# Start of the second layer's projection: expert-row loads, first input-weight chunks and the first tile's norm reordered across SP, ACT and DVE

A Trainium2 kernel in raw Bass, reviewed for correctness before it was run.

## The reference

~~~python
import jax
import jax.numpy as jnp
from jax import lax
import numpy as np
D_MODEL = 1024
BATCH = 1
SEQ = 1024
DEPTH = 2
HEAD_DIM = 64
N_MIXERS = 4
HEADS_PER_MIXER = D_MODEL // (N_MIXERS * HEAD_DIM)
GROUP_WIDTH = HEADS_PER_MIXER * HEAD_DIM
MIX_WIDTH = N_MIXERS * GROUP_WIDTH
BLOCK = 128
NORM_EPS = 1e-6
MLA_Q_RANK = 192
MLA_KV_RANK = 128
MLA_NOPE = 32
MLA_ROPE = 32
MLA_V = HEAD_DIM
ROPE_BASE = 10000.0
DILATED_PAIRS = ((128, 1), (512, 4), (2048, 16))
DIL_ALIGN = BLOCK * 16
SWA_WINDOW = 128
SWA_KV_HEADS = 2
SWA_GROUP = HEADS_PER_MIXER // SWA_KV_HEADS
N_GROUPS = 4
EXPERTS_PER_GROUP = 8
N_EXPERTS = N_GROUPS * EXPERTS_PER_GROUP
TOP_K = 2
D_EXPERT = 256
EXPERT_BLOCK = 128
IN_SPLITS = (MLA_Q_RANK, MLA_KV_RANK, MLA_ROPE, 3 * GROUP_WIDTH, 3 * GROUP_WIDTH, HEADS_PER_MIXER, GROUP_WIDTH, 2 * SWA_KV_HEADS * HEAD_DIM)
IN_WIDTH = sum(IN_SPLITS)
kernel_name = 'hybrid_headgroup_mla_dilated_fox_swa_hmoe'
def rmsnorm(x, g):
    xf = x.astype(jnp.float32)
    y = xf * lax.rsqrt(jnp.mean(xf * xf, axis=-1, keepdims=True) + NORM_EPS)
    return (y * g.astype(jnp.float32)).astype(x.dtype)
def rope(x):
    S, dr = x.shape[1], x.shape[-1]
    inv = ROPE_BASE ** (-jnp.arange(0, dr, 2, dtype=jnp.float32) / dr)
    ang = jnp.arange(S, dtype=jnp.float32)[:, None] * inv[None, :]
    cos = jnp.cos(ang)[None, :, None, :]
    sin = jnp.sin(ang)[None, :, None, :]
    xf = x.astype(jnp.float32)
    x1, x2 = xf[..., : dr // 2], xf[..., dr // 2:]
    return jnp.concatenate([x1 * cos - x2 * sin, x2 * cos + x1 * sin], axis=-1).astype(x.dtype)
def alibi_slopes():
    n = 2 * HEADS_PER_MIXER
    s = 2.0 ** (-8.0 * jnp.arange(1, n + 1, dtype=jnp.float32) / n)
    return s[HEADS_PER_MIXER:], s[:HEADS_PER_MIXER]
def banded_attention(q, k, v, max_dist, unit, slopes, sink=None):
    b, L, hk, g, dh = q.shape
    nb = L // BLOCK
    qb = q.reshape(b, nb, BLOCK, hk, g, dh)
    def band(t):
        t = t.reshape(b, nb, BLOCK, hk, dh)
        prev = jnp.concatenate([jnp.zeros_like(t[:, :1]), t[:, :-1]], axis=1)
        return jnp.concatenate([prev, t], axis=2)
    kc, vc = band(k), band(v)
    s = jnp.einsum('bnqhgd,bnkhd->bnhgqk', qb, kc).astype(jnp.float32) * (dh ** -0.5)
    dist = jnp.arange(BLOCK)[:, None] + BLOCK - jnp.arange(2 * BLOCK)[None, :]
    kpos = jnp.arange(nb)[:, None] * BLOCK + jnp.arange(2 * BLOCK)[None, :] - BLOCK
    valid = ((dist >= 0) & (dist <= max_dist))[None] & (kpos >= 0)[:, None, :]
    s = s - slopes[:, :, None, None] * (dist * unit).astype(jnp.float32)
    s = jnp.where(valid[None, :, None, None], s, -jnp.inf)
    lse = jax.nn.logsumexp(s, axis=-1)
    if sink is not None:
        lse = jnp.logaddexp(lse, sink.astype(jnp.float32)[:, :, None])
    p = jnp.exp(s - lse[..., None]).astype(v.dtype)
    out = jnp.einsum('bnhgqk,bnkhd->bnqhgd', p, vc).reshape(b, L, hk, g, dh)
    lse = jnp.moveaxis(lse, -1, 2).reshape(b, L, hk, g)
    return out, lse
def causal_block_attention(q, k, v, cum=None):
    b, S, h, dk = q.shape
    nb = S // BLOCK
    kpos = jnp.arange(S)
    cum_t = None if cum is None else jnp.swapaxes(cum, 1, 2)
    def one_block(n):
        start = n * BLOCK
        qblk = lax.dynamic_slice_in_dim(q, start, BLOCK, axis=1)
        s = jnp.einsum('bqhd,bkhd->bhqk', qblk, k).astype(jnp.float32) * (dk ** -0.5)
        if cum_t is not None:
            cq = lax.dynamic_slice_in_dim(cum_t, start, BLOCK, axis=2)
            s = s + cq[..., None] - cum_t[:, :, None, :]
        qpos = start + jnp.arange(BLOCK)
        s = jnp.where(kpos[None, :] <= qpos[:, None], s, -jnp.inf)
        p = jax.nn.softmax(s, axis=-1).astype(v.dtype)
        return jnp.einsum('bhqk,bkhd->bqhd', p, v)
    out = lax.map(one_block, jnp.arange(nb))
    return jnp.moveaxis(out, 0, 1).reshape(b, S, h, v.shape[-1])
def dilated_attention(q, k, v, slopes):
    b, S, h, dh = q.shape
    Sp = -(-S // DIL_ALIGN) * DIL_ALIGN
    pad = ((0, 0), (0, Sp - S), (0, 0), (0, 0))
    q, k, v = (jnp.pad(t, pad) for t in (q, k, v))
    outs, lses = [], []
    for window, dil in DILATED_PAIRS:
        L = Sp // dil
        def fold(t):
            return t.reshape(b, L, dil, h, dh).transpose(0, 2, 1, 3, 4).reshape(b * dil, L, h, dh)
        o, lse = banded_attention(fold(q)[:, :, :, None], fold(k), fold(v), window // dil, dil, slopes[:, None])
        outs.append(o[:, :, :, 0].reshape(b, dil, L, h, dh).transpose(0, 2, 1, 3, 4).reshape(b, Sp, h, dh))
        lses.append(lse[..., 0].reshape(b, dil, L, h).transpose(0, 2, 1, 3).reshape(b, Sp, h))
    w = jax.nn.softmax(jnp.stack(lses), axis=0).astype(q.dtype)
    out = jnp.einsum('nbsh,nbshd->bshd', w, jnp.stack(outs))
    return out[:, :S]
def hierarchical_moe(xn, w_rg, b_rg, w_re, b_re, w1, w3, w2):
    b, S, d = xn.shape
    xt = xn.reshape(-1, d)
    T = xt.shape[0]
    g_prob = jax.nn.softmax((xt @ w_rg).astype(jnp.float32) + b_rg.astype(jnp.float32), axis=-1)
    g_sel = jnp.argmax(g_prob, axis=-1)
    p_g = jnp.max(g_prob, axis=-1)
    e_logit = ((xt @ w_re).astype(jnp.float32) + b_re.astype(jnp.float32)).reshape(T, N_GROUPS, EXPERTS_PER_GROUP)
    e_logit = jnp.take_along_axis(e_logit, g_sel[:, None, None], axis=1)[:, 0]
    top_p, top_i = lax.top_k(jax.nn.softmax(e_logit, axis=-1), TOP_K)
    gate = p_g[:, None] * top_p / jnp.sum(top_p, axis=-1, keepdims=True)
    expert = g_sel[:, None] * EXPERTS_PER_GROUP + top_i
    A = T * TOP_K
    flat_e = expert.reshape(-1)
    flat_tok = jnp.repeat(jnp.arange(T), TOP_K)
    flat_gate = gate.reshape(-1)
    order = jnp.argsort(flat_e)
    se = flat_e[order]
    counts = jnp.bincount(flat_e, length=N_EXPERTS)
    start = jnp.cumsum(counts) - counts
    padded = (counts + EXPERT_BLOCK - 1) // EXPERT_BLOCK * EXPERT_BLOCK
    pend = jnp.cumsum(padded)
    pstart = pend - padded
    dest = pstart[se] + jnp.arange(A) - start[se]
    nblk = -(-A // EXPERT_BLOCK) + N_EXPERTS
    P = nblk * EXPERT_BLOCK
    buf_tok = jnp.zeros((P,), jnp.int32).at[dest].set(flat_tok[order])
    buf_gate = jnp.zeros((P,), jnp.float32).at[dest].set(flat_gate[order])
    blk_e = jnp.minimum(jnp.searchsorted(pend, jnp.arange(nblk) * EXPERT_BLOCK, side='right'), N_EXPERTS - 1)
    xbuf = xt[buf_tok].reshape(nblk, EXPERT_BLOCK, d)
    def expert_block(args):
        xb, e = args
        hid = jax.nn.silu(xb @ w1[e]) * (xb @ w3[e])
        return hid @ w2[e]
    ybuf = lax.map(expert_block, (xbuf, blk_e)).reshape(P, d)
    y = jnp.zeros((T, d), xn.dtype).at[buf_tok].add(ybuf * buf_gate[:, None].astype(ybuf.dtype))
    return y.reshape(b, S, d)
def hybrid_layer(x, norm1_g, w_in, mla_gcq, mla_gckv, mla_wuq, mla_wukv, qk_gq, qk_gk, fox_bf, sink, w_o,
                 norm2_g, w_rg, b_rg, w_re, b_re, w1, w3, w2):
    b, S, _ = x.shape
    H, hd = HEADS_PER_MIXER, HEAD_DIM
    slopes_dil, slopes_swa = alibi_slopes()
    u = rmsnorm(x, norm1_g)
    proj = u @ w_in
    offs = [int(o) for o in np.cumsum(IN_SPLITS)[:-1]]
    cq, ckv, kr, pb, pc, fg, pdq, pdkv = jnp.split(proj, offs, axis=-1)
    qa = (rmsnorm(cq, mla_gcq) @ mla_wuq).reshape(b, S, H, MLA_NOPE + MLA_ROPE)
    kva = (rmsnorm(ckv, mla_gckv) @ mla_wukv).reshape(b, S, H, MLA_NOPE + MLA_V)
    ka = jnp.concatenate([kva[..., :MLA_NOPE], jnp.broadcast_to(kr[:, :, None, :], (b, S, H, MLA_ROPE))], axis=-1)
    va = kva[..., MLA_NOPE:]
    qa = rmsnorm(qa, qk_gq[0])
    ka = rmsnorm(ka, qk_gk[0])
    qa = jnp.concatenate([qa[..., :MLA_NOPE], rope(qa[..., MLA_NOPE:])], axis=-1)
    ka = jnp.concatenate([ka[..., :MLA_NOPE], rope(ka[..., MLA_NOPE:])], axis=-1)
    oa = causal_block_attention(qa, ka, va)
    pb = pb.reshape(b, S, 3, H, hd)
    ob = dilated_attention(rmsnorm(pb[:, :, 0], qk_gq[1]), rmsnorm(pb[:, :, 1], qk_gk[1]), pb[:, :, 2], slopes_dil)
    pc = pc.reshape(b, S, 3, H, hd)
    cum = jnp.cumsum(jax.nn.log_sigmoid(fg.astype(jnp.float32) + fox_bf.astype(jnp.float32)), axis=1)
    oc = causal_block_attention(rmsnorm(pc[:, :, 0], qk_gq[2]), rmsnorm(pc[:, :, 1], qk_gk[2]), pc[:, :, 2], cum)
    qd = rmsnorm(pdq.reshape(b, S, SWA_KV_HEADS, SWA_GROUP, hd), qk_gq[3])
    pdkv = pdkv.reshape(b, S, 2, SWA_KV_HEADS, hd)
    od, _ = banded_attention(qd, rmsnorm(pdkv[:, :, 0], qk_gk[3]), pdkv[:, :, 1], SWA_WINDOW - 1, 1,
                             slopes_swa.reshape(SWA_KV_HEADS, SWA_GROUP), sink.reshape(SWA_KV_HEADS, SWA_GROUP))
    mix = jnp.concatenate([oa.reshape(b, S, GROUP_WIDTH), ob.reshape(b, S, GROUP_WIDTH),
                           oc.reshape(b, S, GROUP_WIDTH), od.reshape(b, S, GROUP_WIDTH)], axis=-1)
    h = x + mix @ w_o
    return h + hierarchical_moe(rmsnorm(h, norm2_g), w_rg, b_rg, w_re, b_re, w1, w3, w2)
def setup_inputs(seed: int = 0) -> dict:
    key = jax.random.key(seed)
    ks = jax.random.split(key, 20)
    def nrm(k, shape, scale):
        return jax.random.normal(k, shape, jnp.float32) * scale
    def gain(k, shape):
        return 1.0 + 0.02 * jax.random.normal(k, shape, jnp.float32)
    H = HEADS_PER_MIXER
    return {
        'x': nrm(ks[0], (BATCH, SEQ, D_MODEL), 1.0),
        'norm1_g': gain(ks[1], (DEPTH, D_MODEL)),
        'w_in': nrm(ks[2], (DEPTH, D_MODEL, IN_WIDTH), D_MODEL ** -0.5),
        'mla_gcq': gain(ks[3], (DEPTH, MLA_Q_RANK)),
        'mla_gckv': gain(ks[4], (DEPTH, MLA_KV_RANK)),
        'mla_wuq': nrm(ks[5], (DEPTH, MLA_Q_RANK, H * (MLA_NOPE + MLA_ROPE)), MLA_Q_RANK ** -0.5),
        'mla_wukv': nrm(ks[6], (DEPTH, MLA_KV_RANK, H * (MLA_NOPE + MLA_V)), MLA_KV_RANK ** -0.5),
        'qk_gq': gain(ks[7], (DEPTH, N_MIXERS, HEAD_DIM)),
        'qk_gk': gain(ks[8], (DEPTH, N_MIXERS, HEAD_DIM)),
        'fox_bf': 2.0 + 0.5 * jax.random.normal(ks[9], (DEPTH, H), jnp.float32),
        'sink': nrm(ks[10], (DEPTH, H), 0.5),
        'w_o': nrm(ks[11], (DEPTH, MIX_WIDTH, D_MODEL), 0.5 * MIX_WIDTH ** -0.5),
        'norm2_g': gain(ks[12], (DEPTH, D_MODEL)),
        'w_rg': nrm(ks[13], (DEPTH, D_MODEL, N_GROUPS), D_MODEL ** -0.5),
        'b_rg': nrm(ks[14], (DEPTH, N_GROUPS), 0.01),
        'w_re': nrm(ks[15], (DEPTH, D_MODEL, N_EXPERTS), D_MODEL ** -0.5),
        'b_re': nrm(ks[16], (DEPTH, N_EXPERTS), 0.01),
        'w1': nrm(ks[17], (DEPTH, N_EXPERTS, D_MODEL, D_EXPERT), D_MODEL ** -0.5),
        'w3': nrm(ks[18], (DEPTH, N_EXPERTS, D_MODEL, D_EXPERT), D_MODEL ** -0.5),
        'w2': nrm(ks[19], (DEPTH, N_EXPERTS, D_EXPERT, D_MODEL), D_EXPERT ** -0.5),
    }
def reference(x, norm1_g, w_in, mla_gcq, mla_gckv, mla_wuq, mla_wukv, qk_gq, qk_gk, fox_bf, sink, w_o,
              norm2_g, w_rg, b_rg, w_re, b_re, w1, w3, w2):
    for l in range(DEPTH):
        x = hybrid_layer(x, norm1_g[l], w_in[l], mla_gcq[l], mla_gckv[l], mla_wuq[l], mla_wukv[l], qk_gq[l],
                         qk_gk[l], fox_bf[l], sink[l], w_o[l], norm2_g[l], w_rg[l], b_rg[l], w_re[l], b_re[l],
                         w1[l], w3[l], w2[l])
    return x
_drawn_inputs = setup_inputs
def setup_inputs(seed=0):
    import zlib
    import numpy as np
    out = dict(_drawn_inputs(seed))
    spreads = {}
    factors = {'norm1_g': 2.763,
     'mla_gcq': 6.918,
     'mla_gckv': 5.742,
     'qk_gq': 3.596,
     'qk_gk': 4.575,
     'sink': 8.0}
    for name, (base, spread) in spreads.items():
        noise = np.random.default_rng([zlib.crc32(name.encode()), seed]).standard_normal(out[name].shape)
        drawn = base * np.exp(spread * noise) if base else spread * noise
        out[name] = jnp.asarray(drawn.astype(out[name].dtype))
    for name, factor in factors.items():
        out[name] = (out[name] * factor).astype(out[name].dtype)
    return out
~~~

## The kernel before

This version passed the check below.

Parts that the change does not touch are left out, as marked.

~~~python
import itertools
from contextlib import ExitStack
import concourse.bass as bass
from concourse import mybir
ALU = mybir.AluOpType
ACT = mybir.ActivationFunctionType
AX = mybir.AxisListType
F32 = mybir.dt.float32
I32 = mybir.dt.int32
U32 = mybir.dt.uint32
P = 128
EPS = 1e-6
NEG = -1e30
HD = 64
HEADS = 4
MIXERS = 4
NQR, NKV, NROPE, NNOPE = 192, 128, 32, 32
GW = HEADS * HD
START_LOADS = 16
AHEAD_CHUNKS = (0, 1, 5)
CHUNKS = (352, 384, 384, 384, 388, 512)
AUG = HD + 2
EARLY = (8, 3, 2 * HEADS * HD, 2 * MIXERS, HEADS, HEADS)
BIG = 1e30
class Signal:
    def __init__(self, sem, per_pass):
        self.sem, self.per_pass = sem, per_pass
    def at(self, done, k):
        return done * self.per_pass + k
def trunk(nc, ins, consts, scratch, out):
    x_in = ins["x"]
    _, SEQ, D = x_in.shape
    L = ins["w_o"].shape[0]
    NT = SEQ // P
    KT = D // P
    E = ins["w1"].shape[1]
    F = ins["w1"].shape[3]
    NG = ins["w_rg"].shape[2]
    PER = E // NG
    R = NG + E
    W1D = sum(CHUNKS)
    coff = [sum(CHUNKS[:c]) for c in range(len(CHUNKS))]
    widths = (3 * GW, 3 * GW, 3 * GW, 2 * GW)
    pbase = [NT * sum(widths[:m]) for m in range(MIXERS)]
    out_f = out.rearrange("b s d -> (b s) d")
    x_f = x_in.rearrange("b s d -> (b s) d")
    h_dram, y_dram = scratch["h"], scratch["y"]
    ctx = ExitStack()
    with ctx:
        def sb(name, shape, dt=F32):
            return ctx.enter_context(nc.sbuf_tensor(name, shape, dt))
        def counted(name, per_pass):
            return Signal(ctx.enter_context(nc.semaphore(name)), per_pass)
# ... lines 54 to 56 left out
        bank_pairs = [ctx.enter_context(nc.psum_tensor(f"banks{b}", [P, 1024], F32)) for b in range(4)]
# ... lines 58 to 106 left out
        with nc.Block() as block:
            @block.sync
            def _(sp):
                sp.dma_start(r_tile[:, 2 * D:3 * D], ins["x_turned"][0]).then_inc(project_sems.ux[0].sem, 16)
                load_w_in(sp, s, project_sems, 0, (0,))
                sp.dma_start(r_tile[:, 0:D], x_f[0:P]).then_inc(project_sems.x[0].sem, 16)
                load_w_in(sp, s, project_sems, 0, (1,))
                sp.dma_start(fixed[:, :], consts["fixed"]).then_inc(start_loads.sem, 16)
# ... lines 115 to 118 left out
            def _(dve):
                nc.vector.memset(eps[:, :], EPS)
                nc.vector.memset(gain_qk[:, :], 1.0)
                nc.vector.memset(junk[:, :], 0.0).then_inc(start_sets.sem, 1)
        s.project_sems = project_sems
        s.D = D
# ... lines 125 to 186 left out
        with nc.Block() as block:
            @block.sync
            def _(sp):
                for w_in in project_sems.w_in:
                    sp.wait_ge(w_in.sem, 16 * L)
                sp.wait_ge(project_sems.small.sem, project_sems.small.at(L, 0))
class Shared:
    pass
# ... lines 195 to 205 left out
def load_late_tables(sp, s, g, layer):
    sp.dma_start(s.late_tab[:, :], s.ins["late_tables"][layer]).then_inc(g.late.sem, 16)
def load_w_in(sp, s, g, layer, chunks=range(len(CHUNKS))):
    for c in chunks:
        a, n = P * s.KT * s.coff[c], s.KT * CHUNKS[c]
        src = s.ins["w_in_chunks"][layer][a:a + P * n].rearrange("(p n) -> p n", p=P)
        sp.dma_start(w_in_flat(s, c), src).then_inc(g.w_in[c].sem, 16)
def project_signals(s):
    sig = s.counted
    NT = s.NT
# ... lines 216 to 228 left out
    g.mm = sig("projected", 6 * NT)
    g.mo = sig("projection_out", 7 * NT + 3)
    g.l_sq = sig("latent_squares_summed", 2 * NT)
    g.l_rt = sig("latent_root_taken", NT)
# ... lines 233 to 238 left out
    g.sq = sig("head_squares_ready", 4 * NT)
    g.red = sig("head_squares_summed", NT + 2)
    g.hrt = sig("head_roots_taken", NT + 2)
    g.hr = sig("head_scales_ready", NT + 2)
    g.sc = sig("heads_scaled", 4 * NT)
    g.wl = sig("expand_weights_loaded", 0)
    g.gq = sig("gain_tables_ready", 1)
    return g
def x_loads(s, layer, i):
    half = s.NT // 2
    if layer == 0:
        return 16 * (i + 1)
    return 16 * half + (layer - 1) * (64 + 80 * (half - 1)) + 64 + 80 * i
def y_places(s, t):
    pm = [s.r_proj[:, s.pbase[m]:s.pbase[m] + s.NT * s.widths[m]].rearrange("p (t n) -> p t n", t=s.NT)
          for m in range(4)]
    return [(0, 768, pm[0][:, t, 0:768]), (768, 1024, pm[3][:, t, 0:256]),
            (0, 768, pm[1][:, t, 0:768]), (768, 1024, pm[3][:, t, 256:512])]
def load_y(sp, s, g, t):
    for n, (a, b, place) in enumerate(y_places(s, t)):
        sp.dma_start(place, s.y_dram[(n // 2 * s.NT + t) * P:(n // 2 * s.NT + t + 1) * P, a:b]).then_inc(
            g.x[t % 2].sem, 16)
def project(nc, s, g, layer, block):
    P_, NT, KT = P, s.NT, s.KT
    D = s.D
    x_t = [s.r_tile[:, j * 1024:(j + 1) * 1024] for j in range(2)]
    uT = [s.r_tile[:, 2048 + j * 1024:2048 + (j + 1) * 1024].rearrange("p (k n) -> p k n", n=P) for j in range(2)]
    uT_flat = [s.r_tile[:, 2048 + j * 1024:2048 + (j + 1) * 1024] for j in range(2)]
    latT_flat = [s.r_tile[:, 4800 + j * 384:4800 + (j + 1) * 384] for j in range(2)]
    lat = [s.r_tile[:, 4096 + j * 352:4096 + (j + 1) * 352] for j in range(2)]
    latT = [s.r_tile[:, 4800 + j * 384:4800 + (j + 1) * 384].rearrange("p (k n) -> p k n", n=P) for j in range(2)]
    sqb = s.r_tile[:, 5568:5568 + 1920]
    rot = s.r_tile[:, 7488:7488 + 512].rearrange("p (a h c) -> p a h c", a=4, h=8)
    w_ch = [w_in_chunk(s, c) for c in range(6)]
    pm = [s.r_proj[:, s.pbase[m]:s.pbase[m] + NT * s.widths[m]].rearrange("p (t n) -> p t n", t=NT)
          for m in range(4)]
    s.pm = pm
    w_l = s.w_lat
    bk = s.banks
# ... lines 278 to 283 left out
    def blockfn(block):
        @block.sync
        def _(sp):
            def load_turned(t):
                sp.dma_start(uT_flat[t % 2], ins["x_turned"][t]).then_inc(g.ux[t % 2].sem, 16)
            if layer == 0:
                load_w_in(sp, s, g, 0, range(2, 4))
                load_turned(1)
                load_w_in(sp, s, g, 0, range(4, len(CHUNKS)))
                sp.dma_start(x_t[1], s.x_f[P:2 * P]).then_inc(g.x[1].sem, 16)
            else:
                for j in range(2):
                    sp.wait_ge(g.x[j].sem, x_loads(s, layer, 0))
                load_w_in(sp, s, g, layer, [c for c in range(len(CHUNKS)) if c not in AHEAD_CHUNKS])
            sp.dma_start(w_l[:, 0:GW], ins["mla_wuq"][layer][0:128]).then_inc(g.wl.sem, 16)
            sp.dma_start(w_l[0:64, GW:2 * GW], ins["mla_wuq"][layer][128:192]).then_inc(g.wl.sem, 16)
            sp.dma_start(w_l[:, 2 * GW:2 * GW + 384], ins["mla_wukv"][layer]).then_inc(g.wl.sem, 16)
            load_late_tables(sp, s, g, layer)
            for t in range(NT):
                j = t % 2
                if layer > 0:
                    sp.wait_ge(g.xa.sem, g.xa.at(layer - 1, 4 * (t + 1)))
                    sp.dma_start(s.out_f[t * P:(t + 1) * P], x_t[j]).then_inc(g.xs[j].sem, 16)
                if t + 2 < NT and layer == 0:
                    sp.wait_ge(g.x_sq.sem, g.x_sq.at(0, t + 1))
                    sp.dma_start(x_t[j], s.x_f[(t + 2) * P:(t + 3) * P]).then_inc(g.x[j].sem, 16)
                    sp.wait_ge(g.mm.sem, g.mm.at(0, 6 * (t + 1)))
                    load_turned(t + 2)
                elif t + 2 < NT:
                    sp.wait_ge(g.uT.sem, g.uT.at(layer, 2 * (t + 1)))
                    load_y(sp, s, g, t + 2)
                    sp.wait_ge(g.xs[j].sem, g.xs[j].at(layer - 1, 16 * (t // 2 + 1)))
                    sp.dma_start(x_t[j], s.h_dram[(t + 2) * P:(t + 3) * P]).then_inc(g.x[j].sem, 16)
        @block.tensor
        def _(pe):
            def transpose_x(i, j):
                wait_x(pe, i, j)
                xs = x_t[j].rearrange("p (q k) -> p k q", k=KT)
                for k in range(KT):
                    mm = pe.transpose(bk[3 + k // 4][:, (k % 4) * P:(k % 4 + 1) * P], xs[:, k, :], s.ident[:, :])
                mm.then_inc(g.xT.sem, 1)
            def tile(i, j, last):
                t = 2 * i + j
                def chunk(c):
# ... lines 328 to 337 left out
                    if n > 0:
                        pe.wait_ge(g.mo.sem, g.mo.at(layer, 14 * i + reads + 3))
                    for k in range(KT):
                        mm = pe.matmul(bk[b][:, 0:CHUNKS[c]], uT[j][:, k, :], w_ch[c][:, k, :],
# ... lines 342 to 349 left out
                if layer + t == 0:
                    pe.wait_ge(s.start_loads.sem, START_LOADS)
                pe.wait_ge(g.mo.sem, g.mo.at(layer, 7 * t + 4))
                for n, (a, b) in enumerate(((0, 128), (128, 192), (192, 320))):
                    mm = pe.transpose(bk[5][0:b - a, n * P:(n + 1) * P], lat[j][:, a:b], s.ident[:, :])
                mm.then_inc(g.lT.sem, 1)
# ... lines 356 to 368 left out
            else:
                pe.wait_ge(s.start_sets.sem, 1)
                zeros = bcast(s.junk[:, 0:1], [P, 512])
                for _ in range(4):
                    pe.matmul(bk[5][:, :], zeros[:, 0:P], zeros, start=True, stop=True)
            for i in range(NT // 2 - 1):
                tile(i, 0, False)
                tile(i, 1, False)
            tile(NT // 2 - 1, 0, False)
            tile(NT // 2 - 1, 1, True)
        @block.scalar
        def _(act):
            def square_x(i, j):
                t = 2 * i + j
                wait_x(act, i, j)
                nc.scalar.activation(x_t[j] if layer == 0 else uT_flat[j], x_t[j], ACT.Square, scale=D ** -0.5,
                                     accum_out=s.rx[:, j, 0:1]).then_inc(g.x_sq.sem, 1)
                act.wait_ge(g.x_sq.sem, g.x_sq.at(layer, t + 1))
                nc.scalar.activation(s.rx[:, j, 1:2], s.rx[:, j, 0:1], ACT.Sqrt,
                                     bias=s.eps[:, 0:1]).then_inc(g.x_rt.sem, 1)
            def head_roots(after, out, squares):
                act.wait_ge(g.red.sem, after)
                nc.scalar.activation(out, squares, ACT.Sqrt, scale=1.0 / HD,
                                     bias=s.eps[:, 0:1]).then_inc(g.hrt.sem, 1)
            def tile(i, j, last):
                t = 2 * i + j
                def evac(c):
                    n = 6 * j + c
# ... lines 397 to 401 left out
                    elif c < 3:
                        dst = pm[1][:, t, (c - 1) * 384:c * 384]
                    elif c < 5:
                        dst = pm[2][:, t, (c - 3) * 384:(c - 2) * 384]
                    else:
                        dst = pm[3][:, t, :]
                    if c == 4:
                        nc.scalar.activation(s.fg[:, t, :], bk[b][:, 384:388], ACT.Copy,
                                             scale=s.rx[:, j, 2:3]).then_inc(g.mo.sem, 1)
                    nc.scalar.activation(dst, bk[b][:, 0:(384 if c == 4 else CHUNKS[c])], ACT.Copy,
                                         scale=s.rx[:, j, 2:3]).then_inc(g.mo.sem, 1)
                evac(0)
                act.wait_ge(g.mo.sem, g.mo.at(layer, 7 * t + 4))
                nc.scalar.activation(latT_flat[j][:, 0:192], lat[j][:, 0:192], ACT.Square, scale=192 ** -0.5,
                                     accum_out=s.rl[:, j, 0, 0:1]).then_inc(g.l_sq.sem, 1)
                nc.scalar.activation(latT_flat[j][:, 192:320], lat[j][:, 192:320], ACT.Square, scale=128 ** -0.5,
                                     accum_out=s.rl[:, j, 0, 1:2]).then_inc(g.l_sq.sem, 1)
                act.wait_ge(g.l_sq.sem, g.l_sq.at(layer, 2 * t + 2))
                nc.scalar.activation(s.rl[:, j, 1, :], s.rl[:, j, 0, :], ACT.Sqrt,
                                     bias=s.eps[:, 0:1]).then_inc(g.l_rt.sem, 1)
                evac(1)
                if not last:
                    square_x(i + (j + 1) // 2, (j + 1) % 2)
                if t > 0:
                    head_roots(g.red.at(layer, t), s.rs[:, t - 1, :], s.ssq[:, t - 1, :])
                evac(2)
                evac(3)
                if last:
                    head_roots(g.red.at(layer, t + 1), s.rs[:, t, 8:16], s.ssq[:, t, 8:16])
                if layer + t == 0:
                    act.wait_ge(s.start_loads.sem, START_LOADS)
                act.wait_ge(g.small.sem, g.small.at(layer, g.small.per_pass))
                act.wait_ge(g.lT.sem, g.lT.at(layer, t + 1))
                for n in range(3):
                    q = 64 if n == 1 else P
                    nc.scalar.activation(latT[j][0:q, n, :], bk[5][0:q, n * P:(n + 1) * P], ACT.Copy,
                                         scale=s.gain_lat[0:q, n:n + 1]).then_inc(g.lo.sem, 1)
                evac(4)
                evac(5)
            nc.scalar.activation(s.junk[:, 1:2], s.eps[:, 0:1], ACT.Copy).then_inc(g.mo.sem, 3)
            square_x(0, 0)
            for i in range(NT // 2 - 1):
                tile(i, 0, False)
                tile(i, 1, False)
            tile(NT // 2 - 1, 0, False)
            tile(NT // 2 - 1, 1, True)
            def last_head_roots():
                head_roots(g.red.at(layer, NT + 1), s.rs[:, NT - 1, 16:30], s.ssq[:, NT - 1, 16:30])
                head_roots(g.red.at(layer, NT + 2), s.rs[:, NT - 1, 0:8], s.ssq[:, NT - 1, 0:8])
            s.last_head_roots = last_head_roots
        @block.vector
        def _(dve):
            dve.wait_ge(g.small.sem, g.small.at(layer, 16))
            nc.vector.memset(s.junk[:, 2:3], 0.0).then_inc(g.ao.sem, 1)
            def add_rows(i, j):
                t = 2 * i + j
                dve.wait_ge(g.x[j].sem, x_loads(s, layer, i))
                for n, (a, b, place) in enumerate(y_places(s, t)):
                    if n >= 2:
                        dve.wait_ge(g.xa.sem, g.xa.at(layer - 1, 4 * t + n - 1))
                    nc.vector.tensor_tensor(x_t[j][:, a:b], x_t[j][:, a:b], place, ALU.add).then_inc(g.xa.sem, 1)
            def evac_x(i, j):
                t = 2 * i + j
                def root():
                    dve.wait_ge(g.x_rt.sem, g.x_rt.at(layer, t + 1))
                    nc.vector.reciprocal(s.rx[:, j, 2:3], s.rx[:, j, 1:2]).then_inc(g.x_r.sem, 1)
                if layer > 0:
                    root()
                    dve.wait_ge(g.xT.sem, g.xT.at(layer - 1, t + 1))
                else:
                    dve.wait_ge(g.ux[j].sem, 16 * (i + 1))
                for half in range(2):
                    to = uT[j][:, 4 * half:4 * half + 4, :]
                    turned = bk[3 + half][:, :].rearrange("p (k n) -> p k n", k=4) if layer > 0 else to
                    nc.vector.tensor_tensor(
                        to, turned, bcast(s.gain1[:, 4 * half:4 * half + 4].unsqueeze(2), [P, 4, P]),
                        ALU.mult).then_inc(g.uT.sem, 1)
                if layer == 0:
                    root()
            def sum_squares(after, out, squares):
                dve.wait_ge(g.sq.sem, after)
                nc.vector.tensor_reduce(out, squares.rearrange("p (h c) -> p h c", c=HD), AX.X,
                                        ALU.add).then_inc(g.red.sem, 1)
            def head_scales(after, scales):
                dve.wait_ge(g.hrt.sem, after)
                nc.vector.reciprocal(scales, scales).then_inc(g.hr.sem, 1)
            def tile(i, j, last):
                t = 2 * i + j
                if not last:
                    evac_x(i + (j + 1) // 2, (j + 1) % 2)
                if layer > 0 and not (isinstance(i, int) and i == NT // 2 - 1):
                    add_rows(i + 1, j)
                if t > 0:
                    head_scales(g.hrt.at(layer, t), s.rs[:, t - 1, :])
                if last:
                    sum_squares(g.sq.at(layer, 4 * t + 1), s.ssq[:, t, 8:16], sqb[:, 512:1024])
                dve.wait_ge(g.l_rt.sem, g.l_rt.at(layer, t + 1))
                nc.vector.reciprocal(s.rl[:, j, 2, :], s.rl[:, j, 1, :]).then_inc(g.l_r.sem, 1)
                pa = pm[0][:, t, :]
                kva = bk[7][:, 0:384].rearrange("p (h c) -> p h c", h=HEADS)
                ka = pa[:, GW:2 * GW].rearrange("p (h c) -> p h c", h=HEADS)
# ... lines 503 to 511 left out
                                        ALU.mult).then_inc(g.ao.sem, 1)
                nc.vector.tensor_scalar(pa[:, 2 * GW:3 * GW].rearrange("p (h c) -> p h c", h=HEADS),
                                        kva[:, :, NNOPE:NNOPE + HD], s.rl[:, j, 2, 1:2], None,
                                        ALU.mult).then_inc(g.ao.sem, 1)
                nc.vector.tensor_tensor(ka[:, :, NNOPE:HD],
                                        bcast(lat[j][:, 320:352].unsqueeze(1), [P, HEADS, NROPE]),
                                        bcast(s.ones[:, 0:NROPE].unsqueeze(1), [P, HEADS, NROPE]),
                                        ALU.mult).then_inc(g.ao.sem, 1)
                if not last:
                    sum_squares(g.sq.at(layer, 4 * t + 4), s.ssq[:, t, :], sqb)
            if layer > 0:
                add_rows(0, 0)
                add_rows(0, 1)
            evac_x(0, 0)
            for i in range(NT // 2 - 1):
                tile(i, 0, False)
                tile(i, 1, False)
            tile(NT // 2 - 1, 0, False)
            tile(NT // 2 - 1, 1, True)
            dve.wait_ge(g.small.sem, g.small.at(layer, g.small.per_pass))
            nc.vector.tensor_scalar(s.gain_qk[:, 0:MIXERS], s.gain_raw[:, 0:MIXERS], -HD ** -0.5, None,
                                    ALU.mult)
            nc.vector.tensor_copy(s.gain_qk[:, MIXERS:2 * MIXERS],
                                  s.gain_raw[:, MIXERS:2 * MIXERS]).then_inc(g.gq.sem, 1)
            def last_sums():
                sum_squares(g.sq.at(layer, 4 * NT - 1), s.ssq[:, NT - 1, 16:30], sqb[:, 1024:1920])
                sum_squares(g.sq.at(layer, 4 * NT), s.ssq[:, NT - 1, 0:8], sqb[:, 0:512])
            def last_scales():
                head_scales(g.hrt.at(layer, NT + 1), s.rs[:, NT - 1, 16:30])
# ... lines 541 to 543 left out
        def _(pool):
            wait_alone(pool, s, s.start_loads.sem, START_LOADS)
            wait_alone(pool, s, g.small.sem, g.small.at(layer, g.small.per_pass))
            def square(t, m):
                w = 512 if m < 3 else 384
                pq = pm[m][:, t, 0:w]
                nc.gpsimd.tensor_tensor(sqb[:, 512 * m:512 * m + w], pq, pq, ALU.mult).then_inc(g.sq.sem, 1)
            def scale(t, m):
                n = 8 if m < 3 else 6
                heads = pm[m][:, t, 0:HD * n].rearrange("p (h c) -> p h c", c=HD)
                nc.gpsimd.tensor_tensor(heads, heads, bcast(s.rs[:, t, 8 * m:8 * m + n].unsqueeze(2), [P, n, HD]),
                                        ALU.mult).then_inc(g.sc.sem, 1)
# ... lines 556 to 570 left out
            for t in range(NT):
# ... lines 572 to 577 left out
                for m, reads in ((1, 3), (2, 6), (3, 7)):
                    pool.wait_ge(g.mo.sem, g.mo.at(layer, 7 * t + reads + 3))
                    square(t, m)
                    if last and m == 1:
# ... lines 582 to 593 left out
PAIRS = MIXERS * HEADS // 2
MIXER_OF = (1, 0, 2, 3)
AHEAD = 2
RING = 3
FOX_AT = 4
ROOTS_AT = 2
# ... lines 600 to 657 left out
def attend_signals(s):
    sig = s.counted
    NT = s.NT
# ... lines 661 to 690 left out
def attend(nc, s, g, layer, block):
    NT, SEQ = s.NT, s.SEQ
    HALF = NT // 2
# ... lines 694 to 721 left out
    O = bk[7]
# ... lines 723 to 796 left out
    def _(pe):
# ... lines 798 to 865 left out
        def values(st):
# ... lines 867 to 881 left out
            mm.then_inc(g.pv.sem, 1)
        pe.wait_ge(gp.mo.sem, gp.mo.at(layer, 7 * NT + 3))
        transpose_heads(0, 0)
        transpose_heads(0, 1)
# ... lines 886 to 925 left out
    def _(act):
        act.wait_ge(gp.gq.sem, gp.gq.at(layer, 1))
        for q in (1, 3):
            a, half = q // 2, q % 2
            act.wait_ge(g.tp.sem, g.tp.at(layer, q + 1))
            nc.scalar.activation((qT, kT)[a][0][:, 512 * half:512 * half + 512], ring_bank("qk", (0, q)), ACT.Copy,
                                 scale=s.gain_qk[:, MIXERS * a + MIXER_OF[0]:MIXERS * a + MIXER_OF[0] + 1]).then_inc(
                                     g.ra.sem, 1)
        def forget_gates():
            act.wait_ge(g.fxd.sem, g.fxd.at(layer, 1))
            nc.scalar.activation(s.fox[:, 1], s.fox[:, 0], ACT.Abs).then_inc(g.fxa.sem, 1)
            act.wait_ge(g.fxa.sem, g.fxa.at(layer, 1))
            nc.scalar.activation(s.fox[:, 1], s.fox[:, 1], ACT.Exp, scale=-1.0).then_inc(g.fxa.sem, 1)
            act.wait_ge(g.fxa.sem, g.fxa.at(layer, 2))
            nc.scalar.activation(s.fox[:, 2], s.fox[:, 1], ACT.Ln, bias=s.ones[:, 0:1]).then_inc(g.fxa.sem, 1)
# ... lines 941 to 951 left out
        def weights_out(st, n):
# ... lines 953 to 956 left out
            nc.scalar.activation(pT[st.i % 2][:, at * P:(at + count) * P],
                                 ring_bank("w", (st.i, n))[:, 0:count * P], ACT.Copy).then_inc(g.ra.sem, 1)
        def heads_done(pair, half):
            act.wait_ge(g.pv.sem, g.pv.at(layer, step_of(pair, HALF * (half + 1) - 1).i + 1))
# ... lines 961 to 966 left out
            nc.scalar.activation(mixT[:, 2 * MIXER_OF[pair // 2] + pair % 2, HALF * half:HALF * (half + 1), :],
                                 O.rearrange("p (t n) -> p t n", n=P), ACT.Copy).then_inc(g.on.sem, 1)
            n = 2 * pair + half
            act.wait_ge(g.tp.sem, g.tp.at(layer, ring_at["norm", (pair, half)] + 1))
# ... lines 971 to 974 left out
            nc.scalar.activation(turned_den[n % 2], ring_bank("norm", (pair, half))[0:2 * HALF, 0:P],
                                 ACT.Copy).then_inc(g.ra.sem, 1)
        def sink_terms(x, half):
            b = slice(HALF * half, HALF * (half + 1))
# ... lines 979 to 999 left out
    def _(dve):
# ... lines 1001 to 1076 left out
        def last_heads(step):
            if step == 0:
                dve.wait_ge(gp.mo.sem, gp.mo.at(layer, 7 * NT + 3))
                nc.vector.tensor_tensor(s.fox[:, 0], s.fg[:, :, :],
                                        bcast(s.fox_b[:, :].unsqueeze(1), [P, NT, HEADS]),
# ... lines 1082 to 1124 left out
SKIP = 4096.0
ALONE, FULL, AT_ONCE = 0, 16, 5
QUARTER, LONG = 32, 96
FIRST_KEY = 2.0 ** 18
SETS = 7
ORDER = "TTTTTPTTPTPP"
AFTER_W_O, SPLIT, FIRST_ORDER = 3, 2, (0, 1, 4, 2, 3, 5, 6)
# ... lines 1132 to 1166 left out
def route_signals(s):
    sig = s.counted
    NT, E = s.NT, s.E
# ... lines 1170 to 1203 left out
    U = len(units)
# ... lines 1205 to 1233 left out
    return g
def weight_sets(s, last_layer):
    n13, n2 = s.KT * 2 * s.F, s.F // P * s.D
    n = n13 + n2
# ... lines 1238 to 1246 left out
    return [middle, low, split, after_w_o, beside, *((top, tiles) if last_layer else (tiles, top))]
def tiles_at_sets(s, last_layer):
    return range(s.NT if last_layer else s.F // P)
CHOICE_STEPS, PLACE_STEPS, GATE_STEPS, RANK_STEPS = 14, 6, 6, 8
def route_experts(nc, s, g, layer):
    NT, KT, D, R, NG, E, F = s.NT, s.KT, s.D, s.R, s.NG, s.E, s.F
# ... lines 1253 to 1255 left out
    U = len(units)
# ... lines 1257 to 1299 left out
    yg = [[s.r_win[:, (2 * t + k) * D:(2 * t + k + 1) * D] for k in range(2)] for t in range(NT)]
    def rows(dram, t):
        return dram[t * P:(t + 1) * P]
    def count(eng):
# ... lines 1304 to 1311 left out
    def load_x(eng, t):
        src = s.x_f if layer == 0 else s.out_f
        if layer > 0:
            xs = s.project_sems.xs[t % 2]
            eng.wait_ge(xs.sem, xs.at(layer - 1, 16 * (t // 2 + 1)))
        eng.dma_start(x_t[t % 2], rows(src, t)).then_inc(g.x[t % 2].sem, 16)
    with nc.Block() as block:
        @block.sync
        def _(sp):
# ... lines 1321 to 1329 left out
            with passes(sp):
# ... lines 1331 to 1351 left out
                ranked = [(c, expert(r)) for c, r in first_loads[AT_ONCE:]]
                for n, (c, e) in enumerate(ranked):
                    load_w13(c, e)
                    if n == 0:
# ... lines 1356 to 1360 left out
                for n in range(U):
# ... lines 1362 to 1366 left out
                    if left:
                        sp.wait_ge(g.ym.sem, g.ym.at(done, n))
                    for c, e in left:
                        load_w2(c, e)
                    left = taken
                    if n == U - 3 and not last_layer:
                        sp.wait_ge(g.ym.sem, g.ym.at(done, n))
                        load_w_in(sp, s, s.project_sems, layer + 1, range(len(CHUNKS) - 1, len(CHUNKS)))
                    if n == U - 2:
                        sp.wait_ge(g.ym.sem, g.ym.at(done, n))
                        for t in tiles_at_sets(s, last_layer):
                            sp.dma_start(h_t[t], rows(s.h_dram, t)).then_inc(g.hb.sem, 16)
                        if not last_layer:
                            load_w_in(sp, s, s.project_sems, layer + 1, range(2))
                sp.reg_add(s.reloads, s.reloads, 16 * len(tiles_at_sets(s, last_layer)))
                wait_alone(sp, s, g.hb.sem, sp.snap(s.reloads))
                for j in range(2):
                    wait_alone(sp, s, g.ys[j].sem, g.ys[j].at(done, g.ys[j].per_pass))
                next_round(sp)
            if last_layer:
                for t in range(NT):
                    for k in range(2):
                        sp.dma_start(yg[t][k], rows(s.y_dram, k * NT + t)).then_inc(g.yg[t].sem, 16)
                for t in range(NT):
                    sp.wait_ge(g.ad.sem, 2 * (t + 1))
                    sp.dma_start(rows(s.out_f, t), h_t[t]).then_inc(g.st.sem, 16)
                sp.wait_ge(g.st.sem, 16 * NT)
        @block.gpsimd
        def _(pool):
            for half in range(2):
                s.normalise(pool, PAIRS - 1, half)
            pool.wait_ge(g.h.sem, g.h.at(layer, NT))
# ... lines 1399 to 1408 left out
            def scatter(n):
                col = E + units[n].col
                nc.gpsimd.indirect_dma_start(
                    out=s.y_dram, out_offset=bass.IndirectOffsetOnAxis(ap=slot_rows[:, col:col + 1], axis=0),
                    in_=y_t[n % 2], in_offset=None,
                    bounds_check=2 * NT * P - 1, oob_is_err=False).then_inc(g.ys[n % 2].sem, 16)
# ... lines 1415 to 1431 left out
        def _(pe):
# ... lines 1433 to 1483 left out
            def sum_last_gates():
# ... lines 1485 to 1489 left out
                mm.then_inc(g.tg.sem, 1)
            def rank_slots(bank, c, rows, block):
                to, of = bank[:, E * c:E * c + U], rank_of[rows, E * block:E * block + E]
                pe.matmul(to[:, 0:FULL], slots_t[rows, :], of[:, 0:FULL], start=True, stop=True)
# ... lines 1494 to 1559 left out
            with passes(pe):
# ... lines 1561 to 1570 left out
                def hidden(n):
                    u, j = units[n], n % 2
                    for c, use in u.sets:
                        pe.wait_ge(g.w13[c].sem, g.w13[c].at(done, 32 * (use + 1)))
                    pe.wait_ge(g.to.sem, g.to.at(done, 2 * n + 2))
                    if n >= 2:
                        pe.wait_ge(g.hd.sem, g.hd.at(done, n - 1))
# ... lines 1578 to 1625 left out
        def _(act):
            if not last_layer:
                load_tables(act, s, s.project_sems, layer + 1)
            def scale(t):
                act.wait_ge(g.h.sem, g.h.at(layer, t + 1))
                act.dma_start(rows(s.h_dram, t), h_t[t]).then_inc(g.hs.sem, 16)
                if t + 2 < NT:
                    load_x(act, t + 2)
# ... lines 1634 to 1636 left out
                nc.scalar.activation(s.rx[:, t % 2, 1:2], s.rx[:, t % 2, 0:1], ACT.Sqrt,
                                     bias=s.eps[:, 0:1]).then_inc(g.rt.sem, 1)
            def gate_exps(t):
                j = t % 2
# ... lines 1641 to 1643 left out
            def copy_turned(t):
                act.wait_ge(g.lt.sem, g.lt.at(layer, t + 1))
                if t >= 2:
                    act.wait_ge(g.lm.sem, g.lm.at(layer, t - 1))
                nc.scalar.activation(turned[t % 2][0:HD + R, :], bk[5][0:HD + R, 0:P], ACT.Copy).then_inc(g.lc.sem, 1)
            for t in range(NT):
                scale(t)
                copy_turned(t)
                gate_exps(t)
            with passes(act):
                done = count(act)
                def first_half(n):
                    j, col = n % 2, units[n].col
                    act.wait_ge(g.ym.sem, g.ym.at(done, n + 1))
                    if n >= 2:
                        act.wait_ge(g.ys[j].sem, g.ys[j].at(done, 16 * (n // 2)))
                    nc.scalar.activation(y_t[j][:, 0:512], bk[6][:, :], ACT.Copy,
                                         scale=slot_gates[:, col:col + 1]).then_inc(g.ya.sem, 1)
                act.wait_ge(g.sg.sem, g.sg.at(done, 1) + layer)
                for n in range(U):
                    j, col = n % 2, E + units[n].col
                    act.wait_ge(g.hm.sem, g.hm.at(done, n + 1))
                    nc.scalar.activation(sil[j], bk[2 + j][:, 0:F], ACT.Silu,
                                         scale=slot_gates[:, col:col + 1]).then_inc(g.sl.sem, 1)
                    if n > 0:
                        first_half(n - 1)
                    act.wait_ge(g.ht.sem, g.ht.at(done, n + 1))
                    nc.scalar.activation(hidT[j], bk[4][:, 0:F].rearrange("p (k n) -> p k n", n=P),
                                         ACT.Copy).then_inc(g.ho.sem, 1)
                first_half(U - 1)
                if not last_layer:
                    for j in range(2):
                        wait_alone(act, s, g.ys[j].sem, g.ys[j].at(done, g.ys[j].per_pass))
                next_round(act)
            if not last_layer:
                for t in range(2):
                    load_y(act, s, s.project_sems, t)
        @block.vector
        def _(dve):
            v = nc.vector
            def h_tile(t):
                j = t % 2
                dve.wait_ge(g.wo.sem, g.wo.at(layer, t + 1))
                dve.wait_ge(g.x[j].sem, g.x[j].at(layer, 16 * (t // 2 + 1)))
                v.tensor_tensor(h_t[t], pairs[j][:, :], x_t[j], ALU.add).then_inc(g.h.sem, 1)
            def evac_hT(t):
                dve.wait_ge(g.hT.sem, g.hT.at(layer, t + 1))
                if t == 1:
                    normal = s.attend_sems.nm
# ... lines 1693 to 1700 left out
            def choose(t):
# ... lines 1702 to 1733 left out
                v.tensor_tensor(sums[j][:, 3:4], em[:, t, 1:2], em[:, t, 0:1], ALU.subtract).then_inc(g.gd.sem, 1)
            def place(t):
                j = t % 2
                n = [0]
# ... lines 1738 to 1806 left out
            def gates_out():
                for c in range(2):
                    ins = v.tensor_copy(slot_gates[:, E * c:E * c + U], bk[6][:, E * c:E * c + U])
                ins.then_inc(g.sg.sem, 1)
            dve.wait_ge(s.project_sems.late.sem, s.project_sems.late.at(layer, 16))
            v.memset(gl[:, :, NG:8], NEG)
            v.memset(upto_now[1], 0.0)
# ... lines 1814 to 1853 left out
            with passes(dve):
                done = count(dve)
                def evac_tokens(n):
                    j = n % 2
                    dve.wait_ge(g.xt.sem, g.xt.at(done, n + 1))
                    for half in range(2):
                        v.tensor_tensor(
                            xT[j][:, 4 * half:4 * half + 4, :], bk[half].rearrange("p (k n) -> p k n", k=4),
                            bcast(s.gain2[:, 4 * half:4 * half + 4].unsqueeze(2), [P, 4, P]),
                            ALU.mult).then_inc(g.to.sem, 1)
                def second_half(n):
                    j, col = n % 2, units[n].col
# ... lines 1866 to 1929 left out
def tables(seq, experts_n):
# ... lines 1931 to 1948 left out
    copies = np.where(p // experts_n == 1, -FIRST_KEY, np.tile(keys, P // experts_n))
    fixed = [np.eye(P), np.ones((P, P)), p[:, None] <= p[None, :], p[:, None] < p[None, :],
             np.tile(p, (P, 1)), cs.reshape(P, -1), p[:, None] % HD == 0, targets,
# ... lines 1952 to 1957 left out
_INS = ("x", "mla_wuq", "mla_wukv", "w_o", "w_rg", "w_re", "w1", "w3", "w2")
def laid_out(inputs):
# ... lines 1960 to 1973 left out
    raw = [np.concatenate([ones, np.tile(a[:, 1:].transpose(0, 2, 1), (1, P // HD, 1))], 2) for a in (gq, gk)]
    heads = [to_all(np.tile(a[:, 0], (1, HEADS))) for a in (gq, gk)]
# ... lines 1976 to 1980 left out
def kernel(**inputs):
# ... lines 1982 to 1986 left out
    for name, a in [*((name, inputs[name]) for name in _INS), *laid_out(inputs).items()]:
        a = np.ascontiguousarray(a)
        arrays["in_" + name] = a
        ins[name] = nc.dram_tensor("in_" + name, a.shape, F32, kind="ExternalInput").ap()
    seq, d = inputs["x"].shape[1:]
    for name, a in tables(seq, inputs["w1"].shape[1]).items():
        arrays["table_" + name] = a
        consts[name] = nc.dram_tensor("table_" + name, a.shape, mybir.dt.from_np(a.dtype), kind="ExternalInput").ap()
    depth = inputs["w_o"].shape[0]
    scratch = {
        "h": nc.dram_tensor("residual", (seq, d), F32, kind="Internal").ap(),
        "den": nc.dram_tensor("denominators", (depth, 2 * PAIRS, 2, seq // P // 2, P), F32, kind="Internal").ap(),
        "cum": nc.dram_tensor("gate_sums", (depth, seq // P, HEADS, P), F32, kind="Internal").ap(),
        "y": nc.dram_tensor("expert_rows", (2 * seq, d), F32, kind="Internal").ap(),
    }
    out = nc.dram_tensor("out", inputs["x"].shape, F32, kind="ExternalOutput").ap()
# ... lines 2003 to 2005 left out
~~~

## The change

The change shortens the hand-over from the expert stage of one layer to the projection of the next. Each tile's expert rows now arrive in two strided DMAs instead of four, tile 0 from the ACT queue and tile 1 from the SP queue. Only chunk 5 of `w_in` is prefetched inside the expert loop, chunk 0 follows right after it, and the rest load in the projection. For the first tile, DVE evacuates the transposed activations before it needs the RMS root, so the squares go to `sqb` instead of `uT`, and the square-root table is warmed early.

~~~diff
--- before.py
+++ after.py
@@ -16,9 +16,9 @@
 MIXERS = 4
 NQR, NKV, NROPE, NNOPE = 192, 128, 32, 32
 GW = HEADS * HD
 START_LOADS = 16
-AHEAD_CHUNKS = (0, 1, 5)
+AHEAD_CHUNKS, FIRST_CHUNK = (5,), 0
 CHUNKS = (352, 384, 384, 384, 388, 512)
 AUG = HD + 2
 EARLY = (8, 3, 2 * HEADS * HD, 2 * MIXERS, HEADS, HEADS)
 BIG = 1e30
@@ -247,18 +247,20 @@
 def x_loads(s, layer, i):
     half = s.NT // 2
     if layer == 0:
         return 16 * (i + 1)
-    return 16 * half + (layer - 1) * (64 + 80 * (half - 1)) + 64 + 80 * i
+    return 16 * half + (layer - 1) * (32 + 48 * (half - 1)) + 32 + 48 * i
 def y_places(s, t):
     pm = [s.r_proj[:, s.pbase[m]:s.pbase[m] + s.NT * s.widths[m]].rearrange("p (t n) -> p t n", t=s.NT)
           for m in range(4)]
     return [(0, 768, pm[0][:, t, 0:768]), (768, 1024, pm[3][:, t, 0:256]),
             (0, 768, pm[1][:, t, 0:768]), (768, 1024, pm[3][:, t, 256:512])]
 def load_y(sp, s, g, t):
-    for n, (a, b, place) in enumerate(y_places(s, t)):
-        sp.dma_start(place, s.y_dram[(n // 2 * s.NT + t) * P:(n // 2 * s.NT + t + 1) * P, a:b]).then_inc(
-            g.x[t % 2].sem, 16)
+    rows = s.y_dram.rearrange("(k t p) d -> t p k d", k=2, p=P)[t]
+    outer = s.r_proj[:, 0:2 * s.NT * s.widths[0]].rearrange("p (k t n) -> p k t n", k=2, t=s.NT)[:, :, t, :]
+    inner = s.pm[3][:, t, 0:512].rearrange("p (k n) -> p k n", k=2)
+    for a, b, place in ((0, 768, outer), (768, 1024, inner)):
+        sp.dma_start(place, rows[:, :, a:b]).then_inc(g.x[t % 2].sem, 16)
 def project(nc, s, g, layer, block):
     P_, NT, KT = P, s.NT, s.KT
     D = s.D
     x_t = [s.r_tile[:, j * 1024:(j + 1) * 1024] for j in range(2)]
@@ -293,9 +295,9 @@
                 sp.dma_start(x_t[1], s.x_f[P:2 * P]).then_inc(g.x[1].sem, 16)
             else:
                 for j in range(2):
                     sp.wait_ge(g.x[j].sem, x_loads(s, layer, 0))
-                load_w_in(sp, s, g, layer, [c for c in range(len(CHUNKS)) if c not in AHEAD_CHUNKS])
+                load_w_in(sp, s, g, layer, [c for c in range(len(CHUNKS)) if c not in (FIRST_CHUNK, *AHEAD_CHUNKS)])
             sp.dma_start(w_l[:, 0:GW], ins["mla_wuq"][layer][0:128]).then_inc(g.wl.sem, 16)
             sp.dma_start(w_l[0:64, GW:2 * GW], ins["mla_wuq"][layer][128:192]).then_inc(g.wl.sem, 16)
             sp.dma_start(w_l[:, 2 * GW:2 * GW + 384], ins["mla_wukv"][layer]).then_inc(g.wl.sem, 16)
             load_late_tables(sp, s, g, layer)
@@ -377,12 +379,12 @@
             tile(NT // 2 - 1, 0, False)
             tile(NT // 2 - 1, 1, True)
         @block.scalar
         def _(act):
-            def square_x(i, j):
+            def square_x(i, j, to):
                 t = 2 * i + j
                 wait_x(act, i, j)
-                nc.scalar.activation(x_t[j] if layer == 0 else uT_flat[j], x_t[j], ACT.Square, scale=D ** -0.5,
+                nc.scalar.activation(x_t[j] if layer == 0 else to, x_t[j], ACT.Square, scale=D ** -0.5,
                                      accum_out=s.rx[:, j, 0:1]).then_inc(g.x_sq.sem, 1)
                 act.wait_ge(g.x_sq.sem, g.x_sq.at(layer, t + 1))
                 nc.scalar.activation(s.rx[:, j, 1:2], s.rx[:, j, 0:1], ACT.Sqrt,
                                      bias=s.eps[:, 0:1]).then_inc(g.x_rt.sem, 1)
@@ -420,9 +422,9 @@
                 nc.scalar.activation(s.rl[:, j, 1, :], s.rl[:, j, 0, :], ACT.Sqrt,
                                      bias=s.eps[:, 0:1]).then_inc(g.l_rt.sem, 1)
                 evac(1)
                 if not last:
-                    square_x(i + (j + 1) // 2, (j + 1) % 2)
+                    square_x(i + (j + 1) // 2, (j + 1) % 2, uT_flat[(j + 1) % 2])
                 if t > 0:
                     head_roots(g.red.at(layer, t), s.rs[:, t - 1, :], s.ssq[:, t - 1, :])
                 evac(2)
                 evac(3)
@@ -437,10 +439,10 @@
                     nc.scalar.activation(latT[j][0:q, n, :], bk[5][0:q, n * P:(n + 1) * P], ACT.Copy,
                                          scale=s.gain_lat[0:q, n:n + 1]).then_inc(g.lo.sem, 1)
                 evac(4)
                 evac(5)
-            nc.scalar.activation(s.junk[:, 1:2], s.eps[:, 0:1], ACT.Copy).then_inc(g.mo.sem, 3)
-            square_x(0, 0)
+            nc.scalar.activation(s.junk[:, 1:2], s.eps[:, 0:1], ACT.Sqrt).then_inc(g.mo.sem, 3)
+            square_x(0, 0, sqb[:, 0:D])
             for i in range(NT // 2 - 1):
                 tile(i, 0, False)
                 tile(i, 1, False)
             tile(NT // 2 - 1, 0, False)
@@ -464,10 +466,12 @@
                 t = 2 * i + j
                 def root():
                     dve.wait_ge(g.x_rt.sem, g.x_rt.at(layer, t + 1))
                     nc.vector.reciprocal(s.rx[:, j, 2:3], s.rx[:, j, 1:2]).then_inc(g.x_r.sem, 1)
+                first_tile = isinstance(i, int) and i + j == 0
                 if layer > 0:
-                    root()
+                    if not first_tile:
+                        root()
                     dve.wait_ge(g.xT.sem, g.xT.at(layer - 1, t + 1))
                 else:
                     dve.wait_ge(g.ux[j].sem, 16 * (i + 1))
                 for half in range(2):
@@ -475,9 +479,9 @@
                     turned = bk[3 + half][:, :].rearrange("p (k n) -> p k n", k=4) if layer > 0 else to
                     nc.vector.tensor_tensor(
                         to, turned, bcast(s.gain1[:, 4 * half:4 * half + 4].unsqueeze(2), [P, 4, P]),
                         ALU.mult).then_inc(g.uT.sem, 1)
-                if layer == 0:
+                if layer == 0 or first_tile:
                     root()
             def sum_squares(after, out, squares):
                 dve.wait_ge(g.sq.sem, after)
                 nc.vector.tensor_reduce(out, squares.rearrange("p (h c) -> p h c", c=HD), AX.X,
@@ -520,10 +524,11 @@
                 if not last:
                     sum_squares(g.sq.at(layer, 4 * t + 4), s.ssq[:, t, :], sqb)
             if layer > 0:
                 add_rows(0, 0)
+            evac_x(0, 0)
+            if layer > 0:
                 add_rows(0, 1)
-            evac_x(0, 0)
             for i in range(NT // 2 - 1):
                 tile(i, 0, False)
                 tile(i, 1, False)
             tile(NT // 2 - 1, 0, False)
@@ -1375,15 +1380,16 @@
                     if n == U - 2:
                         sp.wait_ge(g.ym.sem, g.ym.at(done, n))
                         for t in tiles_at_sets(s, last_layer):
                             sp.dma_start(h_t[t], rows(s.h_dram, t)).then_inc(g.hb.sem, 16)
-                        if not last_layer:
-                            load_w_in(sp, s, s.project_sems, layer + 1, range(2))
                 sp.reg_add(s.reloads, s.reloads, 16 * len(tiles_at_sets(s, last_layer)))
                 wait_alone(sp, s, g.hb.sem, sp.snap(s.reloads))
                 for j in range(2):
                     wait_alone(sp, s, g.ys[j].sem, g.ys[j].at(done, g.ys[j].per_pass))
                 next_round(sp)
+            if not last_layer:
+                load_w_in(sp, s, s.project_sems, layer + 1, (FIRST_CHUNK,))
+                load_y(sp, s, s.project_sems, 1)
             if last_layer:
                 for t in range(NT):
                     for k in range(2):
                         sp.dma_start(yg[t][k], rows(s.y_dram, k * NT + t)).then_inc(g.yg[t].sem, 16)
@@ -1675,10 +1681,9 @@
                     for j in range(2):
                         wait_alone(act, s, g.ys[j].sem, g.ys[j].at(done, g.ys[j].per_pass))
                 next_round(act)
             if not last_layer:
-                for t in range(2):
-                    load_y(act, s, s.project_sems, t)
+                load_y(act, s, s.project_sems, 0)
         @block.vector
         def _(dve):
             v = nc.vector
             def h_tile(t):
~~~

## The check

The check is the build for the chip, then a run in the instruction-level simulator with its race detector on. The run must end, and the outputs must be finite and agree with the reference within bounds. The ways it can end:

A. it passes
B. a data race: two accesses to the same memory (SBUF, PSUM or DRAM) that nothing orders, a PSUM bank conflict among them
C. a semaphore race: a wait that different increments can meet, or an increment or clear that is not ordered with a wait and can change what the wait sees
D. deadlock or hang: instructions wait on each other for ever, whether the build finds the cycle, the simulator stops, or the run times out
E. NaN or inf turns up in an output or on the way
F. wrong values: finite, but they differ from the reference by more than the check allows
G. a read of memory that was never written or still holds another tile's data, or an access out of bounds
H. the build refuses the kernel: no space, an operand or instruction that the hardware rules do not allow, or a check of the builder such as low-precision accumulation
I. the chip stops the program with an error

## The review, before the run

Sizes: NT = 8, half = 4, L = 2, so the changed branches act in layer 1 and at the end of layer 0's expert stage.

**Load counts.** Layer 0 leaves 64 on each `g.x[j]`. `load_y` now adds 2 × 16, so the first wait is 64 + 32 = 96. Each later tile adds 32 for the rows and 16 for `h_dram`, which matches `32 + 48 * i`. The next load on a semaphore is issued only after `uT` of the previous tile, so a later DMA cannot fill an earlier wait. Safe.

**Layout of `load_y`.** `widths[0] == widths[1] == 768`, and `pm[1]` starts at NT·768. So `outer` at k = 0, 1 is `pm[0][:, t]` and `pm[1][:, t]`. `inner` gives `pm[3][:, t, 0:256]` and `256:512`. Source rows are (k·8 + t)·128 + p. These match `y_places`, and dim 0 is still the partition. Safe.

**SP issuing chunk 0 and tile 1.** Both come after SP's own waits on `g.ys[j]` at `per_pass`. These are the waits ACT had before its loads, so the scatters and the work feeding them are finished. Chunk 1 moves behind the `g.x` waits. The set {0}, {5}, {1..4} covers every chunk. Safe.

**`sqb` as scratch.** ACT writes `sqb[:, 0:1024]` and then waits for `x_sq` itself. Pool's first square waits for `mo` at 7t + 6, which ACT raises later. Ordered. The move is needed, because DVE now writes `uT[0]` without waiting for ACT.

**Order on DVE.** `add_rows(0, 0)`, `evac_x(0, 0)`, `add_rows(0, 1)` keeps the `xa` counts at 4 and then 8. `evac_x(0, 0)` needs PE's transpose (`xa` ≥ 4), and `root()` needs ACT's square (`xa` ≥ 4). There is no cycle. Layer 0 already evacuates before `root()`, so ACT's evacuation presumably waits for `x_r`; that line is not shown.

**Sqrt warm-up.** It reads `eps` and writes `junk[:, 1:2]`, which PE's zeros do not use. It is finite, and `mo` still rises by 3.

**Reuse of `x_t[0]`: the least trusted place.** In layer 1, SP at t = 0 runs `sp.wait_ge(g.xa.sem, ... 4 * (t + 1))` and stores `x_t[0]`. It then waits `g.uT` at 2, loads tile 2's rows and waits `xs[0]`. Finally it issues `sp.dma_start(x_t[j], s.h_dram[(t + 2) * P:...])`, which overwrites `x_t[0]`.

Three engines read the old `x_t[0]`:
- SP's store is covered by `xs[0]`.
- PE's transposes are covered by `xT`, then DVE, then `uT`.
- ACT's `activation(..., x_t[j], ACT.Square, ...)` was covered only because `root()` came first. DVE waited for `x_rt`, which follows `x_sq`, before raising `uT`.

With `first_tile`, `root()` moves behind both `uT` increments. `uT` ≥ 2 then implies `xa` ≥ 4 and `xT` ≥ 1, and nothing about ACT. The `xs[0]` chain starts from `xa` ≥ 4 as well. No other visible wait on SP before this DMA involves ACT's square of this layer.

Layer 0, which also evacuates before `root()`, has the missing wait explicitly: `sp.wait_ge(g.x_sq.sem, g.x_sq.at(0, t + 1))`. The layer-1 branch has no counterpart. The DMA write into `x_t[0]` is therefore unordered against ACT's read of it. The Trainium skill's architecture overview says engines run as independent processors ordered only by semaphores.

In time, ACT reads 1024 elements in a little over a microsecond. The transposes, two evacuations and the store's completion probably take longer, so the values would likely come out right. A detector that follows semaphore order should still report the pair. Tiles 1 to 7 keep `root()` first and stay covered.

**Numerics and build.** The arithmetic is unchanged, no new operand form looks illegal, and no bank changes hands.

Chances: A 15%, B 75%, C 3%, D 2%, E 1%, F 2%, G 1%, H 1%, I 0%.

Forecast: B.

## The result

The version failed with a data race.

~~~text
RaceCondition: Single-core race (core 0)
WRITE(r_tile) without proper synchronization with prior op READ(r_tile) which is Activation instruction #498, but this WRITE is only synchronized with Activation instructions through #496. The current op is SDMA packets on HWDGE queue of SP (qSPDynamicHW) engines 0,1,2,3,4,5,6,7,8,9,10,11,12,13,14,15 (#207 on engine 0).
Prior Instruction I-9530 : ACT Activation wait:S[x_summed]>=4 out=[dt.float32@r_tile_set+5568:[[8192, 128], [1, 1024]], dt.float32@rx_set:[[6, 128], [1, 1]]] in=[dt.float32@r_tile_set:[[8192, 128], [1, 1024]], 0, 0.03125, 0] func=ActivationFunctionType.Square  update:S[x_squares_summed]++1
Current Instruction I-8875 :  SP DMACopy wait:S[x_stored0]>=16 out=[dt.float32@r_tile_set:[[8192, 128], [1, 1024]]] in=[dt.float32@residual_set+262144:[[1024, 128], [1, 1024]]] queue=qSPDynamicHW mode=Copy oob_is_err=True cce_op=AluOpType.bypass single_packet=False ant_dge_precooked=True  update:S[x_loaded0]+=16
~~~

## The repair

A later version passed the same check. Against the failing version:

~~~diff
--- before.py
+++ after.py
@@ -308,18 +308,20 @@
                     sp.dma_start(s.out_f[t * P:(t + 1) * P], x_t[j]).then_inc(g.xs[j].sem, 16)
                 if t + 2 < NT and layer == 0:
                     sp.wait_ge(g.x_sq.sem, g.x_sq.at(0, t + 1))
                     sp.dma_start(x_t[j], s.x_f[(t + 2) * P:(t + 3) * P]).then_inc(g.x[j].sem, 16)
                     sp.wait_ge(g.mm.sem, g.mm.at(0, 6 * (t + 1)))
                     load_turned(t + 2)
                 elif t + 2 < NT:
                     sp.wait_ge(g.uT.sem, g.uT.at(layer, 2 * (t + 1)))
                     load_y(sp, s, g, t + 2)
+                    if t == 0:
+                        sp.wait_ge(g.x_sq.sem, g.x_sq.at(layer, 1))
                     sp.wait_ge(g.xs[j].sem, g.xs[j].at(layer - 1, 16 * (t // 2 + 1)))
                     sp.dma_start(x_t[j], s.h_dram[(t + 2) * P:(t + 3) * P]).then_inc(g.x[j].sem, 16)
         @block.tensor
         def _(pe):
             def transpose_x(i, j):
                 wait_x(pe, i, j)
                 xs = x_t[j].rearrange("p (q k) -> p k q", k=KT)
                 for k in range(KT):
                     mm = pe.transpose(bk[3 + k // 4][:, (k % 4) * P:(k % 4 + 1) * P], xs[:, k, :], s.ident[:, :])
~~~

## Why

**The fault.** In layer 1, nothing orders ACT's first read of `x_t[0]` before the DMA that refills that buffer with tile 2.

The tool names both sides:
- The earlier op is an ACT `Square`. It reads `r_tile` at offset 0, 1024 wide, and writes at 5568, which is `sqb[:, 0:D]`. Its wait `x_summed>=4` is `xa.at(0, 4)`, so this is `square_x(0, 0, sqb[:, 0:D])` of layer 1.
- The later op is an SP copy into offset 0, 1024 wide, from `residual` at 262144. That is 2·128·1024, so it is row block t + 2 = 2 and the loop trip is t = 0. Its wait `x_stored0>=16` is `xs[0].at(0, 16)`.

The conflict is over the input `x_t[0]`. The new output place `sqb` is not part of it.

**How the order was lost.** At t = 0 SP waits `g.xa` at 4, stores `x_t[0]`, waits `g.uT` at 2 within the layer, loads tile 2's rows and waits `xs[0]` at 16. Then it issues the refill.

Before the change, DVE ran `root()` ahead of the two `uT` increments. `root()` waits for `x_rt`. ACT raises `x_rt` only after its own `act.wait_ge(g.x_sq.sem, g.x_sq.at(layer, t + 1))`. So `uT` at 2 implied that the square had finished reading `x_t[0]`, although SP's layer-1 branch waits on no increment of ACT's square.

The change adds `if not first_tile:` before that call and moves the first tile's `root()` after the evacuation, through `if layer == 0 or first_tile:`. Of the accesses to `x_t[0]`, `uT` at 2 now covers DVE's row sums and PE's transposes, but not ACT's square. The store chain starts from `xa` at 4, the same event that releases the square, so it says nothing about the square either. This is why the message reports synchronisation through Activation #496 and not #498.

Layer 0 also evacuates before `root()`, but its SP branch carries the explicit wait `sp.wait_ge(g.x_sq.sem, g.x_sq.at(0, t + 1))`. The layer-1 branch had no such line.

**The repair.** The two added lines remove the fault:

`if t == 0:`
`sp.wait_ge(g.x_sq.sem, g.x_sq.at(layer, 1))`

The increment of `x_sq` sits on the `Square` itself. The wait therefore covers exactly the missing read and comes before the refill on SP. This is a real edge, not a way around the checker. It is enough for t = 0 alone, because tiles 1 to 7 of layer 1 still run `root()` before raising `uT`. It closes no cycle: the square's wait, as printed in the message, is on `x_summed` at 4, a count that tile 0's row sums reach without this SP DMA. The repaired version passed, so the rest of the change (two-DMA `load_y`, new load counts, chunk order, `sqb` scratch, `Sqrt` warm-up) stood without alteration.

Putting `root()` first again for the first tile should also restore the order, at the price of the overlap the change wanted. That variant is not run.

**Not settled.** The evidence does not show which instruction Activation #496 is. It also does not show whether the refill ever overlapped the read in simulated time, since the run ended with the ordering error and no values are shown.

## On a chip

The missing order is real on the chip: if ACT were late, the refill could overwrite `x_t[0]` during the square and give tile 0 a wrong mean square, and so a wrong scale on its projected rows. By the timings in the Trainium skill ("ScalarE: Activation LUTs" and "DMA: Bandwidth & Descriptors"), the square, with immediate scale and bias, takes about 1 µs, while the store that SP waits for has a fixed cost near 2 µs, so the harm would probably not show. No chip run is shown.

## The review in hindsight

The forecast was right, in letter, place and pair of accesses. The deciding step was listing every reader of the old `x_t[0]` and asking what covers each one: ACT's square "was covered only because `root()` came first". The comparison with layer 0's explicit `x_sq` wait then showed what layer 1 lacked, and the repair adds that wait.

There is one small flaw. The sentence "Three engines read the old `x_t[0]`" omits DVE, whose `add_rows` reads and writes the same buffer in place. That access is ordered through `xa` at 4, which the review's next paragraph states, so the omission cost nothing.

## What to carry to other kernels

When a wait is moved later on one engine, find every other engine that waits on the increments it used to precede. Those increments may now promise less. For each buffer refilled by a DMA, list all readers and writers of the old contents and name the semaphore that covers each; a cover that runs through a third engine can vanish when that engine is reordered, with no change at the refill. If a sibling branch with the same order has an explicit wait, check that the changed branch has one too.
